# A change to a kernel

A Trainium2 kernel in Tile. Each change is traced through the code before it is run; then its result is given, and at the end why.

## The inputs

From the reference program:

~~~python
D_MODEL = 1024
BATCH = 1
SEQ = 256
DEPTH = 1
HEAD_DIM = 64
MIX_WIDTH = D_MODEL
RWKV_WIDTH = MIX_WIDTH // 2
MOBA_WIDTH = MIX_WIDTH - RWKV_WIDTH
RWKV_HEADS = RWKV_WIDTH // HEAD_DIM
MOBA_HEADS = MOBA_WIDTH // HEAD_DIM
DECAY_LORA = max(32, int(round(1.8 * D_MODEL ** 0.5 / 32)) * 32)
AAA_LORA = max(32, int(round(1.8 * D_MODEL ** 0.5 / 32)) * 32)
GATE_LORA = max(32, int(round(0.6 * D_MODEL ** 0.8 / 32)) * 32)
RWKV_LN_EPS = 64e-5
RWKV_PROJ = 3 * RWKV_WIDTH + DECAY_LORA + AAA_LORA + GATE_LORA
MOBA_PROJ = 3 * MOBA_WIDTH
IN_COLS = RWKV_PROJ + MOBA_PROJ
MOBA_BLOCK = 256
MOBA_TOPK = 3
MOBA_QUERY_CHUNK = 16
N_EXPERTS = 32
TOP_K = 4
D_FF = D_MODEL
SWIGLU_LIMIT = 7.0
SWIGLU_ALPHA = 1.702
EXPERT_ROWS = 128
NORM_EPS = 1e-6
kernel_name = 'hybrid_rwkv7_moba_moe_adaln_block'
~~~

The reference program's inputs, by name, type and shape:

~~~text
x: float32 [1, 256, 1024]
c: float32 [1, 1024]
w_ada: float32 [1, 1024, 6144]
b_ada: float32 [1, 6144]
norm1_g: float32 [1, 1024]
w_in: float32 [1, 1024, 3360]
rwkv_mu: float32 [1, 1824]
rwkv_w0: float32 [1, 512]
rwkv_w_up: float32 [1, 64, 512]
rwkv_a0: float32 [1, 512]
rwkv_a_up: float32 [1, 64, 512]
rwkv_g_up: float32 [1, 160, 512]
rwkv_k_k: float32 [1, 512]
rwkv_k_a: float32 [1, 512]
rwkv_r_k: float32 [1, 8, 64]
rwkv_ln_g: float32 [1, 512]
rwkv_ln_b: float32 [1, 512]
q_norm_g: float32 [1, 64]
k_norm_g: float32 [1, 64]
w_out: float32 [1, 1024, 1024]
norm2_g: float32 [1, 1024]
w_router: float32 [1, 1024, 32]
b_router: float32 [1, 32]
w_gate_up: float32 [1, 32, 1024, 2048]
b_gate_up: float32 [1, 32, 2048]
w_down: float32 [1, 32, 1024, 1024]
b_down: float32 [1, 32, 1024]
~~~

## The kernel

This version passes the check below. Parts that the changes do not touch are left out, as marked.

~~~python
import math
from contextlib import ExitStack
import numpy as np
import concourse.bass as bass
import concourse.tile as tile
from concourse import mybir
from concourse.bass import ds
import concourse._compat as _compat
def _warn_once_fixed(msg, *args, **kwargs):
    kwargs.pop("level", None)
_compat.warn_once_per_call_stack = _warn_once_fixed
_compat.log.warn_once_per_call_stack = _warn_once_fixed
bass.log.warn_once_per_call_stack = _warn_once_fixed
F32 = mybir.dt.float32
I32 = mybir.dt.int32
AF = mybir.ActivationFunctionType
ALU = mybir.AluOpType
AX = mybir.AxisListType
PSUM = bass.MemoryType.PSUM
D = 1024
T = 256
KC = 8
NE = 32
SL = 64
DECAY = math.exp(-0.5)
NORM_EPS = 1e-6
LN_EPS = 64e-5
_CST = {}
def _consts():
    cols = []
    def put(name, a):
        a = np.asarray(a, np.float32)
        _CST[name] = (sum(x.shape[1] for x in cols), a.shape[1])
        cols.append(a)
    p = np.arange(128)
    s = p % 64
    j = np.arange(64)
    put("ident", np.eye(128))
    put("tri", (p[:, None] < p[None, :]))
    put("iota", np.broadcast_to(j[None, :], (128, 64)))
    put("ones", np.ones((128, 1)))
    strict = (s[:, None] < j[None, :]).astype(np.float32)
    incl = (s[:, None] <= j[None, :]).astype(np.float32)
    lo = (p < 64)[:, None]
    put("mgb", np.where(lo, np.hstack([strict, incl]), np.hstack([incl, strict])))
    put("mkg", np.where(lo, np.hstack([incl, strict]), np.hstack([strict, incl])))
    for l in range(1, 6):
        b = 2 ** l
        m = (s[:, None] // (2 * b) == j[None, :] // (2 * b)) & ((s // b) % 2 == 1)[:, None] & ((j // b) % 2 == 0)[None, :]
        put(f"lev{l}", -m.astype(np.float32))
    put("lev0", -((s[:, None] % 2 == 1) & (j[None, :] == s[:, None] - 1)).astype(np.float32))
    put("id64", (s[:, None] == j[None, :]))
    k = np.arange(256)
    d2 = (k[None, :] - 128 - p[:, None]).astype(np.float32)
    d1 = (np.arange(128)[None, :] - p[:, None]).astype(np.float32)
    dd = np.hstack([d2, d1])
    put("dist", np.where(dd > 0, np.float32(-1e30), dd))
    put("reset", np.broadcast_to((k % 64 != 0)[None, :], (128, 256)))
    put("blk", (p[:, None] // 64 == p[None, :] // 64))
    put("blk2", (p[:, None] // 64 == np.arange(2)[None, :]))
    return np.ascontiguousarray(np.hstack(cols))
_CONST = _consts()
NKEEP = 128 + 128 + 64 + 1
NU = 22
_ROWS = {}
_n = 0
for _name, _r in (("c", 8), ("norm1_g", 8), ("norm2_g", 8), ("rwkv_mu", 15), ("rwkv_w0", 4), ("rwkv_a0", 4),
                  ("rwkv_k_k", 4), ("rwkv_k_a", 4), ("rwkv_r_k", 4), ("q_norm_g", 1), ("k_norm_g", 1)):
    _ROWS[_name] = (_n, _r)
    _n += _r
NROW = _n
def body(ctx, tc, cst, x, c, w_ada, b_ada, norm1_g, w_in, rwkv_mu, rwkv_w0, rwkv_w_up, rwkv_a0, rwkv_a_up, rwkv_g_up,
         rwkv_k_k, rwkv_k_a, rwkv_r_k, rwkv_ln_g, rwkv_ln_b, q_norm_g, k_norm_g, w_out, norm2_g, w_router, b_router,
         w_gate_up, b_gate_up, w_down, b_down, out, dbg=None, stop=99):
    nc = tc.nc
    mm = nc.tensor.matmul
    tr = nc.tensor.transpose
    act = nc.scalar.activation
    V = nc.vector
    G = nc.gpsimd
    cp = ctx.enter_context(tc.tile_pool(name="cp", bufs=1))
    up = ctx.enter_context(tc.tile_pool(name="up", bufs=NU))
    sm = ctx.enter_context(tc.tile_pool(name="sm", bufs=2))
    pp = ctx.enter_context(tc.tile_pool(name="pp", bufs=1, space=PSUM))
    def U(name):
        return up.tile([128, 2048], F32, name=name, tag="u")
    def S2(name, dims=None):
        t = sm.tile([128, 512], F32, name=name, tag="s2", bufs=8)
        return t
    def PA(name):
        return pp.tile([128, 2, 512], F32, name=name, tag="A", bufs=2)
    def PB(name):
        return pp.tile([128, 512], F32, name=name, tag="B", bufs=4)
    def dump(name, t):
        if dbg is not None and name in dbg:
            nc.gpsimd.dma_start(out=dbg[name], in_=t)
    def dram(ap, offset, dims):
        return bass.AP(tensor=ap.tensor, offset=ap.offset + offset, ap=dims)
    X = U("X").rearrange("p (t d) -> p t d", t=2)
    for t in range(2):
        nc.sync.dma_start(out=X[:, t, :], in_=x[0, t * 128:(t + 1) * 128, :])
    CK = cp.tile([128, NKEEP], F32, name="cst_k")
    CH = U("cst_h")
    pack = cp.tile([128, 128], F32, name="pack")
    V.memset(pack, 0.0)
    nc.scalar.dma_start(out=CK, in_=cst[:, 0:NKEEP])
    nc.scalar.dma_start(out=CH[:, 0:cst.shape[1] - NKEEP], in_=cst[:, NKEEP:])
    for name, ap in (("c", c), ("norm1_g", norm1_g), ("norm2_g", norm2_g), ("rwkv_mu", rwkv_mu), ("rwkv_w0", rwkv_w0),
                     ("rwkv_a0", rwkv_a0), ("rwkv_k_k", rwkv_k_k), ("rwkv_k_a", rwkv_k_a), ("rwkv_r_k", rwkv_r_k)):
        r0, n = _ROWS[name]
        size = int(np.prod(ap.shape))
        full = size // 128
        nc.scalar.dma_start(out=pack[r0:r0 + full, :], in_=dram(ap, 0, [[128, full], [1, 128]]))
        if size % 128:
            nc.scalar.dma_start(out=pack[r0 + full:r0 + full + 1, 0:size % 128],
                                in_=dram(ap, full * 128, [[128, 1], [1, size % 128]]))
    for name, ap in (("q_norm_g", q_norm_g), ("k_norm_g", k_norm_g)):
        nc.scalar.dma_start(out=pack[_ROWS[name][0]:_ROWS[name][0] + 1, :].rearrange("p (a b) -> p a b", a=2),
                            in_=dram(ap, 0, [[64, 1], [0, 2], [1, 64]]))
    def cc(name, lo=0, n=None):
        o, w = _CST[name]
        b = o + lo
        e = o + (w if n is None else lo + n)
        return CK[:, b:e] if o < NKEEP else CH[:, b - NKEEP:e - NKEEP]
    ident = cc("ident")
    ones = cc("ones")
    plan = []
    def q(name, fills):
        plan.append((name, fills))
    def ada(g, k):
        return lambda t: nc.sync.dma_start(out=t, in_=w_ada[0, k * 128:(k + 1) * 128, g * 2048:(g + 1) * 2048])
    for k in range(KC):
        q(("ada", 0, k), ada(0, k))
    def win(c0, w):
        def f(t):
            nc.sync.dma_start(out=t.rearrange("p (k n) -> p k n", k=KC)[:, :, 0:w],
                              in_=w_in[0, :, c0:c0 + w].rearrange("(k p) n -> p k n", p=128))
        return f
    def winm(c0, h):
        def f(t):
            nc.sync.dma_start(out=t.rearrange("p (k n) -> p k n", k=4),
                              in_=w_in[0, h * 512:(h + 1) * 512, c0:c0 + 512].rearrange("(k p) n -> p k n", p=128))
        return f
    for name, c0 in (("lo", 1536), ("k0", 512), ("k1", 768), ("r0", 0), ("r1", 256), ("v0", 1024), ("v1", 1280)):
        q(("win", name), win(c0, 256))
    for i, name in enumerate("qkv"):
        for h in range(2):
            q(("winm", name, h), winm(1824 + 512 * i, h))
    for g in (1, 2):
        for k in range(KC):
            q(("ada", g, k), ada(g, k))
    def wom(i):
        return lambda t: nc.sync.dma_start(out=t.rearrange("p (k n) -> p k n", k=2),
                                           in_=w_out[0, 512 + 256 * i:768 + 256 * i, :].rearrange("(k p) n -> p k n", p=128))
    def wor(i):
        def f(t):
            for half in range(2):
                hh = 1 - half
                nc.sync.dma_start(
                    out=t[:, half * 1024:(half + 1) * 1024],
                    in_=dram(w_out, (4 * i + hh) * 64 * D, [[128 * D, 2], [D, 64], [1, D]]))
        return f
    for i in range(2):
        q(("wo", "m", i), wom(i))
    for i in range(2):
        q(("wo", "r", i), wor(i))
    def gu(e, k):
        return lambda t: nc.sync.dma_start(out=t, in_=w_gate_up[0, e, k * 128:(k + 1) * 128, :])
    def dn(e, i):
        return lambda t: nc.sync.dma_start(out=t.rearrange("p (k n) -> p k n", k=2),
                                           in_=w_down[0, e, i * 256:(i + 1) * 256, :].rearrange("(k p) n -> p k n", p=128))
    for e in range(NE):
        for k in range(KC):
            q(("gu", e, k), gu(e, k))
        if e:
            for i in range(4):
                q(("dn", e - 1, i), dn(e - 1, i))
    for i in range(4):
        q(("dn", NE - 1, i), dn(NE - 1, i))
    S = {"next": 0, "head": 2, "peak": 2}
    W = {}
    def load_next():
        name, f = plan[S["next"]]
        t = U("w_" + "_".join(str(z) for z in name))
        f(t)
        W[name] = t
        S["next"] += 1
    def pump():
        while S["next"] < len(plan) and len(W) + max(S["head"], S["peak"]) < NU:
            load_next()
    def done(name):
        W.pop(name)
        pump()
    def need(name):
        while name not in W:
            assert len(W) + S["head"] < NU, ("no slot", name)
            load_next()
        return W[name]
    def take(name):
        S["head"] += 1
        assert len(W) + S["head"] <= NU, (name, S, list(W))
        return U(name)
    def drop(n=1, peak=None):
        S["head"] -= n
        if peak is not None:
            S["peak"] = peak
        pump()
    S["peak"] = 16
    pump()
    wm = take("wm")
# ... lines 211 to 215 left out
    nc.scalar.dma_start(out=wg[0:32, 1, :], in_=rwkv_g_up[0, 128:160, :])
    wx = wm[:, 1536:1792].rearrange("p (k n) -> p k n", k=KC)
    nc.scalar.dma_start(out=wx, in_=w_in[0, :, 1792:1824].rearrange("(k p) n -> p k n", p=128))
    lor = take("lor")
# ... lines 220 to 228 left out
    wr = cp.tile([128, KC, NE], F32, name="wr")
    nc.scalar.dma_start(out=wr, in_=w_router[0].rearrange("(k p) n -> p k n", p=128))
    br = cp.tile([128, NE], F32, name="br")
    nc.scalar.dma_start(out=br, in_=dram(b_router, 0, [[0, 128], [1, NE]]))
    bgu = cp.tile([128, 512], F32, name="bgu")
    for i in range(4):
        nc.scalar.dma_start(out=bgu[32 * i:32 * i + 32, :], in_=b_gate_up[0, :, i * 512:(i + 1) * 512])
    pk = PB("pk")
    tr(pk[:, 0:128], pack, ident)
    par = cp.tile([128, 128], F32, name="par")
    V.tensor_copy(par, pk[:, 0:128])
    def pr(name, i=0):
        return par[:, _ROWS[name][0] + i:_ROWS[name][0] + i + 1]
    def prs(name):
        r0, n = _ROWS[name]
        return par[:, r0:r0 + n]
    sc = cp.tile([128, KC], F32, name="sc")
    act(sc, prs("c"), AF.Sigmoid)
    V.tensor_tensor(out=sc, in0=sc, in1=prs("c"), op=ALU.mult)
    omu = cp.tile([128, 15], F32, name="omu")
    V.tensor_scalar(omu, prs("rwkv_mu"), -1.0, 1.0, op0=ALU.mult, op1=ALU.add)
    oka = cp.tile([128, 4], F32, name="oka")
    V.tensor_scalar(oka, prs("rwkv_k_a"), -1.0, 1.0, op0=ALU.mult, op1=ALU.add)
    qg = cp.tile([128, 1], F32, name="qg")
    V.tensor_scalar(qg, pr("q_norm_g"), 0.125, None, op0=ALU.mult)
    mhalf = cp.tile([128, 1], F32, name="mhalf")
    V.memset(mhalf, -0.5)
    def mods(g):
        a = take(f"acc{g}")
        G.memset(a, 0.0)
        nc.scalar.dma_start(out=a[0:1, :], in_=b_ada[0:1, g * 2048:(g + 1) * 2048])
        for k in range(KC):
            w = need(("ada", g, k))
            V.scalar_tensor_tensor(a, w, sc[:, k:k + 1], a, op0=ALU.mult, op1=ALU.add)
            done(("ada", g, k))
        return a
    def columns(a, lo, n, name):
        ps = PB("pcol")
        for i in range(n):
            mm(ps[:, i:i + 1], a[:, lo + i * 128:lo + (i + 1) * 128], ones, start=True, stop=True)
        r = cp.tile([128, n], F32, name=name)
        V.tensor_copy(r, ps[:, 0:n])
        return r
    def rms(t, src, dst):
        ss = sm.tile([128, 2], F32, name="rss")
        act(dst, src, AF.Square, accum_out=ss[:, 0:1])
        V.tensor_scalar(ss[:, 0:1], ss[:, 0:1], 1.0 / D, NORM_EPS, op0=ALU.mult, op1=ALU.add)
        G.tensor_tensor(out=ss[:, 1:2], in0=ss[:, 0:1], in1=mhalf, op=ALU.pow)
        V.tensor_scalar(dst, src, ss[:, 1:2], None, op0=ALU.mult)
    hT = take("hT").rearrange("p (k t) -> p k t", k=KC)
    xn = take("xn").rearrange("p (t d) -> p t d", t=2)
    for t in range(2):
# ... lines 281 to 296 left out
    A1 = cp.tile([128, KC], F32, name="A1")
# ... lines 298 to 305 left out
    def project(dst, lhs, mcol, rows=128, ps=None):
        ps = PB("pj")
        for k in range(KC):
            mm(ps[0:rows, 0:256], lhs(k), hT[:, k, :], start=(k == 0), stop=(k == KC - 1))
        sh = shifts[nsh[0] % 2]
        nsh[0] += 1
        act(sh[0:rows, 1:257], ps[0:rows, 0:256], AF.Copy, scale=pr("rwkv_mu", mcol)[0:rows])
        V.scalar_tensor_tensor(dst, ps[0:rows, 0:256], omu[0:rows, mcol:mcol + 1], sh[0:rows, 0:256], op0=ALU.mult, op1=ALU.add)
    def wv(name):
        return need(("win", name)).rearrange("p (k n) -> p k n", k=KC)
    KR = take("kr").rearrange("p (a b t) -> p a b t", a=2, b=4)
    kraw, r = KR[:, 0], KR[:, 1]
    VS = take("vs").rearrange("p (a b t) -> p a b t", a=2, b=4)
    v, sg = VS[:, 0], VS[:, 1]
    AB = take("ab").rearrange("p (a b t) -> p a b t", a=2, b=4)
# ... lines 321 to 333 left out
        ps = PA("pz")
# ... lines 335 to 344 left out
    CE = take("ce").rearrange("p (a b t) -> p a b t", a=2, b=4)
    cs, En = CE[:, 0], CE[:, 1]
    EB = take("eb").rearrange("p (a b t) -> p a b t", a=2, b=4)
# ... lines 348 to 351 left out
    lbias = cp.tile([128, 1], F32, name="lbias")
    V.memset(lbias, 8.0 * math.log(2.0))
    for i in range(2):
        ps = PB("pn")
# ... lines 356 to 358 left out
        act(o, o, AF.Ln, scale=65536.0)
    for i in range(2):
        o = rn[:, 2 * i:2 * i + 2, :]
        act(o, o, AF.Exp, scale=-0.5, bias=lbias)
# ... lines 363 to 381 left out
    BK = take("bk").rearrange("p (b c a n) -> p b c a n", a=2, b=4, c=4)
    hs = [slice(0, 64), slice(64, 128)]
    KRG = [take(f"krg{h}").rearrange("p (b c n) -> p b c n", b=4, c=4) for h in range(2)]
# ... lines 385 to 392 left out
    V.tensor_tensor(out=kp, in0=kp, in1=kraw, op=ALU.mult)
    V.tensor_tensor(out=aa, in0=aa, in1=kk, op=ALU.mult)
# ... lines 395 to 409 left out
    drk = cp.tile([128, 4, 2], F32, name="drk")
    for p in range(4):
        V.tensor_scalar(drk[:, p, :], cc("blk2"), pr("rwkv_r_k", p), None, op0=ALU.mult)
    dec = cp.tile([128, 4, 4], F32, name="dec")
# ... lines 414 to 418 left out
    bon = cp.tile([128, 4, 4], F32, name="bon")
    ps = PB("pbon")
# ... lines 421 to 428 left out
    BV = take("bv").rearrange("p (a c b n) -> p a c b n", a=2, c=4, b=4)
    bv, ysb = BV[:, 0], BV[:, 1]
    for i in range(2):
        ps = PB("pvt")
# ... lines 433 to 448 left out
    XZ = take("xz").rearrange("p (a n) -> p a n", a=2)
    Xi = XZ[:, 0, :].rearrange("p (b g c n) -> p b g c n", b=4, g=2, c=2)
    Zi = XZ[:, 1, :].rearrange("p (h b n) -> p h b n", h=2, b=8)
    YT = take("yt").rearrange("p (a n) -> p a n", a=2)
    Yi = YT[:, 0, :].rearrange("p (b g h n) -> p b g h n", b=4, g=2, h=2)
    TT = YT[:, 1, :].rearrange("p (b c n) -> p b c n", b=4, c=4)
    GB = take("gb").rearrange("p (b c n) -> p b c n", b=4, c=4)
    SB = take("sb").rearrange("p (b c h n) -> p b c h n", b=4, c=4, h=2)
    for i in range(4):
        ps = PB("pg")
# ... lines 459 to 461 left out
        V.tensor_tensor(out=GB[:, i], in0=ps.rearrange("p (c n) -> p c n", c=4), in1=cc("mgb")[:, None, :].to_broadcast([128, 4, 128]), op=ALU.mult)
    for i in range(2):
        ps = PB("pa0")
# ... lines 465 to 469 left out
        V.tensor_tensor(out=xv, in0=ps.rearrange("p (c n) -> p c n", c=8), in1=cc("lev0")[:, None, :].to_broadcast([128, 8, 64]), op=ALU.mult)
        V.tensor_tensor(out=xv, in0=xv, in1=cc("id64")[:, None, :].to_broadcast([128, 8, 64]), op=ALU.add)
    for i in range(4):
        ps = PB("pg")
# ... lines 474 to 481 left out
        ps = PB("psb")
# ... lines 483 to 486 left out
    def flip():
        for i in range(2):
            ps = PB("pyt")
            for j in range(4):
                p, g = 2 * i + j // 2, j % 2
                tr(ps[:, j * 128:(j + 1) * 128], Xi[:, p, g, :, :].rearrange("p c n -> p (c n)"), ident)
            act(Yi[:, 2 * i:2 * i + 2].rearrange("p b g h n -> p (b g h n)"), ps, AF.Copy)
# ... lines 494 to 520 left out
        ps = PB("ptt")
# ... lines 522 to 539 left out
    for c_ in range(4):
# ... lines 541 to 556 left out
        if c_ < 3:
            pst = PB("pst")
            for p in range(4):
                for hh in range(2):
                    mm(pst[hs[hh], p * 64:p * 64 + 64], SB[:, p, c_, hh, :], RS2[:, p, c_, hh, :], start=True, stop=True)
            for hh in range(2):
                pv = pst[hs[hh], 0:256].rearrange("p (b n) -> p b n", b=4)
                o = RS1[hs[hh], :, c_ + 1, hh, :]
                V.tensor_tensor(out=o, in0=pv, in1=RS1[hs[hh], :, c_, hh, :], op=ALU.add)
                V.tensor_tensor(out=o, in0=o, in1=dec[hs[hh], c_, :, None].to_broadcast([64, 4, 64]), op=ALU.mult)
        for p in range(4):
            for hh in range(2):
                mm(psw[hs[1 - hh], hh, p * 64:p * 64 + 64], GB[hs[hh], p, c_, ro[hh]:ro[hh] + 64], RS2[hs[hh], p, c_, hh, :], start=False, stop=True, skip_group_check=True)
        y = ysb[:, c_]
        act(y[64:128], psw[64:128, 0, 0:256].rearrange("p (b n) -> p b n", b=4), AF.Copy)
        V.tensor_copy(y[0:64], psw[0:64, 1, 0:256].rearrange("p (b n) -> p b n", b=4))
        st = sm.tile([128, 3, 4], F32, name="gst")
        ysq = S2("ysq")[:, 0:256].rearrange("p (b n) -> p b n", b=4)
        V.tensor_reduce(out=st[:, 0, :], in_=y, axis=AX.X, op=ALU.add)
        V.scalar_tensor_tensor(y, st[:, 0, :, None].to_broadcast([128, 4, 64]), -1.0 / 64, y, op0=ALU.mult, op1=ALU.add)
        act(ysq, y, AF.Square)
        V.tensor_reduce(out=st[:, 1, :], in_=ysq, axis=AX.X, op=ALU.add)
        V.tensor_scalar(st[:, 1, :], st[:, 1, :], 1.0 / 64, LN_EPS, op0=ALU.mult, op1=ALU.add)
        G.tensor_tensor(out=st[:, 2, :], in0=st[:, 1, :], in1=mhalf.to_broadcast([128, 4]), op=ALU.pow)
        V.tensor_tensor(out=y, in0=y, in1=st[:, 2, :, None].to_broadcast([128, 4, 64]), op=ALU.mult)
        V.tensor_tensor(out=y, in0=y, in1=lng, op=ALU.mult)
        V.tensor_tensor(out=y, in0=y, in1=bv[:, c_], op=ALU.add)
        ps = PB("pyo")
        for b_ in range(2):
            tr(ps[:, b_ * 128:(b_ + 1) * 128], y[:, 2 * b_:2 * b_ + 2, :].rearrange("p b n -> p (b n)"), ident)
        tok = slice(c_ * 64, c_ * 64 + 64)
        V.tensor_tensor(out=yT[:, :, :, tok], in0=ps[:, 0:256].rearrange("p (b h t) -> p b h t", b=2, h=2), in1=gT[:, :, :, tok], op=ALU.mult)
    dump("yT", yT)
    drop(10, peak=9)
    if stop <= 1:
        return
    QK = take("qk").rearrange("p (a t n) -> p a t n", a=2, t=2)
    MV = take("mv").rearrange("p (a t n) -> p a t n", a=2, t=2)
    vt, msq = MV[:, 0], MV[:, 1]
    QKT = take("qkt").rearrange("p (a b t) -> p a b t", a=2, b=4)
    mst = cp.tile([128, 2, 2, 8], F32, name="mst")
    for i, name in enumerate("qkv"):
        ps = [PB("pm0"), PB("pm1")]
        for k in range(KC):
            w = need(("winm", name, k // 4)).rearrange("p (k n) -> p k n", k=4)
            for t in range(2):
                mm(ps[t], hT[:, k, t * 128:(t + 1) * 128], w[:, k % 4, :], start=(k == 0), stop=(k == KC - 1))
            if k % 4 == 3:
                done(("winm", name, k // 4))
        for t in range(2):
            if i == 2:
                act(vt[:, t, :], ps[t], AF.Copy)
            else:
                act(QK[:, i, t, :], ps[t], AF.Copy)
                act(msq[:, t, :], ps[t], AF.Square)
                V.tensor_reduce(out=mst[:, t, i, :], in_=msq[:, t, :].rearrange("p (h n) -> p h n", h=8), axis=AX.X, op=ALU.add)
                V.tensor_scalar(mst[:, t, i, :], mst[:, t, i, :], 1.0 / 64, NORM_EPS, op0=ALU.mult, op1=ALU.add)
                G.tensor_tensor(out=mst[:, t, i, :], in0=mst[:, t, i, :], in1=mhalf.to_broadcast([128, 8]), op=ALU.pow)
                qv = QK[:, i, t, :].rearrange("p (h n) -> p h n", h=8)
                V.tensor_tensor(out=qv, in0=qv, in1=mst[:, t, i, :, None].to_broadcast([128, 8, 64]), op=ALU.mult)
                pt = PB("pqt")
                for p in range(4):
                    tr(pt[:, p * 128:(p + 1) * 128], QK[:, i, t, p * 128:(p + 1) * 128], ident)
                act(QKT[:, i, :, t * 128:(t + 1) * 128], pt.rearrange("p (b t) -> p b t", b=4), AF.Copy,
                    scale=(qg if i == 0 else pr("k_norm_g")))
    drop(2)
    ym = take("ym").rearrange("p (a b t) -> p a b t", a=2, b=4)[:, 0]
    for p in range(4):
        ps = PA("ps")
        for hh in range(2):
            h = hs[hh]
            mm(ps[:, hh, 0:256], QKT[h, 0, p, 128:256], QKT[h, 1, p, :], start=True, stop=True)
            mm(ps[:, hh, 256:384], QKT[h, 0, p, 0:128], QKT[h, 1, p, 0:128], start=True, stop=True)
        po = PB("po")
        for hh in range(2):
            hd = 2 * p + hh
            pb = S2("prob")
            sm_ = sm.tile([128, 6], F32, name="smx")
            V.scalar_tensor_tensor(pb[:, 0:384], cc("dist"), 2.0 ** -(hd + 1), ps[:, hh, 0:384], op0=ALU.mult, op1=ALU.add)
            for qc, sl_ in enumerate((slice(256, 384), slice(0, 256))):
                V.tensor_reduce(out=sm_[:, qc:qc + 1], in_=pb[:, sl_], axis=AX.X, op=ALU.max)
            V.tensor_scalar(sm_[:, 0:2], sm_[:, 0:2], -1.0, None, op0=ALU.mult)
            for qc, sl_ in enumerate((slice(256, 384), slice(0, 256))):
                act(pb[:, sl_], pb[:, sl_], AF.Exp, bias=sm_[:, qc:qc + 1], accum_out=sm_[:, 2 + qc:3 + qc])
            V.reciprocal(sm_[:, 4:6], sm_[:, 2:4])
            for qc, sl_ in enumerate((slice(256, 384), slice(0, 256))):
                V.tensor_scalar(pb[:, sl_], pb[:, sl_], sm_[:, 4 + qc:5 + qc], None, op0=ALU.mult)
            pt = PB("ppt")
            tr(pt[:, 0:128], pb[:, 256:384], ident)
            tr(pt[:, 128:256], pb[:, 0:128], ident)
            tr(pt[:, 256:384], pb[:, 128:256], ident)
            PT = S2("PT")
            act(PT[:, 0:384], pt[:, 0:384], AF.Copy)
            mm(po[hs[hh], 0:256], vt[:, 0, hd * 64:(hd + 1) * 64], PT[:, 0:256], start=True, stop=False, skip_group_check=True)
            mm(po[hs[hh], 128:256], vt[:, 1, hd * 64:(hd + 1) * 64], PT[:, 256:384], start=False, stop=True, skip_group_check=True)
        V.tensor_copy(ym[:, p, :], po[:, 0:256])
    dump("ym", ym)
    drop(3)
    if stop <= 2:
        return
    a1 = mods(1)
    s2 = columns(a1, 1024, 8, "s2")
    GA = take("ga").rearrange("p (a n) -> p a n", a=2)
    for n in range(2):
        ps = PB("pg1")
        mm(ps, ones.to_broadcast([128, 128]), a1[:, n * 512:(n + 1) * 512], start=True, stop=True)
        act(GA[:, 0, n * 512:(n + 1) * 512], ps, AF.Copy)
    drop(1)
    a2 = mods(2)
    c2 = columns(a2, 0, 8, "c2")
    A2 = cp.tile([128, KC], F32, name="A2")
    V.scalar_tensor_tensor(A2, c2, 1.0, prs("norm2_g"), op0=ALU.add, op1=ALU.mult)
    for n in range(2):
        ps = PB("pg1")
        mm(ps, ones.to_broadcast([128, 128]), a2[:, 1024 + n * 512:1024 + (n + 1) * 512], start=True, stop=True)
        act(GA[:, 1, n * 512:(n + 1) * 512], ps, AF.Copy)
    drop(1)
    g1, g2 = GA[:, 0], GA[:, 1]
    bd = take("bd")[0:32, 0:1024]
    nc.scalar.dma_start(out=bd, in_=b_down[0])
    g2z = cp.tile([128, 512], F32, name="g2z")
    V.tensor_copy(g2z[0:64], g2[0:64, 0:512])
    V.tensor_copy(g2z[64:128], g2[64:128, 512:1024])
    V.tensor_tensor(out=bd, in0=bd, in1=g2[0:32, :], op=ALU.mult)
    def wout(kind, t, lhs):
        for n in range(2):
            ps = PB("pwo")
            for i in range(4):
                w = need(("wo", kind, i // 2)).rearrange("p (k n) -> p k n", k=2)
                mm(ps, lhs(i, t), w[:, i % 2, n * 512:(n + 1) * 512], start=(i == 0), stop=(i == 3))
            ot = S2("ot")
            V.tensor_tensor(out=ot, in0=ps, in1=g1[:, n * 512:(n + 1) * 512], op=ALU.mult)
            xs = X[:, t, n * 512:(n + 1) * 512]
            G.tensor_tensor(out=xs, in0=xs, in1=ot, op=ALU.add)
    for t in range(2):
        wout("m", t, lambda i, t: ym[:, i, t * 128:(t + 1) * 128])
    for i in range(2):
        done(("wo", "m", i))
    for t in range(2):
        wout("r", t, lambda i, t: yT[:, i // 2, i % 2, t * 128:(t + 1) * 128])
    for i in range(2):
        done(("wo", "r", i))
    dump("x1", X)
    drop(2, peak=6)
    xn2 = take("xn2").rearrange("p (t d) -> p t d", t=2)
    h2 = take("h2").rearrange("p (k t) -> p k t", k=KC)
    for t in range(2):
        rms(t, X[:, t, :], xn2[:, t, :])
        for h in range(2):
            ps = PB("pxt2")
            for i in range(4):
                k = h * 4 + i
                tr(ps[:, i * 128:(i + 1) * 128], xn2[:, t, k * 128:(k + 1) * 128], ident)
            for i in range(4):
                k = h * 4 + i
                o = h2[:, k, t * 128:(t + 1) * 128]
                if i % 2:
                    act(o, ps[:, i * 128:(i + 1) * 128], AF.Identity, scale=A2[:, k:k + 1], bias=s2[:, k:k + 1])
                else:
                    V.tensor_scalar(o, ps[:, i * 128:(i + 1) * 128], A2[:, k:k + 1], s2[:, k:k + 1], op0=ALU.mult, op1=ALU.add)
    rt = cp.tile([128, 2, 6, NE], F32, name="rt")
    lg, msk, tmp, wt_, rk = (rt[:, :, i, :] for i in range(5))
    rs_ = cp.tile([128, 2, 16], F32, name="rs_")
    for t in range(2):
        ps = PB("plg")
        for k in range(KC):
            mm(ps[:, 0:NE], h2[:, k, t * 128:(t + 1) * 128], wr[:, k, :], start=(k == 0), stop=(k == KC - 1))
        V.tensor_tensor(out=lg[:, t, :], in0=ps[:, 0:NE], in1=br, op=ALU.add)
        v8 = rs_[:, t, 0:8]
        V.max(out=v8, in_=lg[:, t, :])
        V.tensor_scalar(msk[:, t, :], lg[:, t, :], v8[:, 3:4], None, op0=ALU.is_gt)
        V.tensor_reduce(out=rs_[:, t, 8:9], in_=msk[:, t, :], axis=AX.X, op=ALU.add)
        V.tensor_scalar(rs_[:, t, 9:10], rs_[:, t, 8:9], -1.0, 4.5, op0=ALU.mult, op1=ALU.add)
        V.tensor_scalar(tmp[:, t, :], lg[:, t, :], v8[:, 3:4], None, op0=ALU.is_equal)
        V.tensor_tensor_scan(wt_[:, t, :], ones.to_broadcast([128, NE]), tmp[:, t, :], 0.0, op0=ALU.mult, op1=ALU.add)
        V.tensor_scalar(wt_[:, t, :], wt_[:, t, :], rs_[:, t, 9:10], None, op0=ALU.is_lt)
        V.tensor_tensor(out=tmp[:, t, :], in0=tmp[:, t, :], in1=wt_[:, t, :], op=ALU.mult)
        V.tensor_tensor(out=msk[:, t, :], in0=msk[:, t, :], in1=tmp[:, t, :], op=ALU.add)
        V.tensor_scalar(rs_[:, t, 10:11], v8[:, 0:1], -1.0, None, op0=ALU.mult)
        act(wt_[:, t, :], lg[:, t, :], AF.Exp, bias=rs_[:, t, 10:11])
        V.scalar_tensor_tensor(wt_[:, t, :], wt_[:, t, :], 1.0, msk[:, t, :], op0=ALU.mult, op1=ALU.mult, accum_out=rs_[:, t, 11:12])
        V.reciprocal(rs_[:, t, 12:13], rs_[:, t, 11:12])
        V.tensor_scalar(wt_[:, t, :], wt_[:, t, :], rs_[:, t, 12:13], None, op0=ALU.mult)
        ps = PB("prk")
        if t:
            mm(ps[:, 0:NE], ones.to_broadcast([128, 128]), msk[:, 0, :], start=True, stop=False)
        mm(ps[:, 0:NE], cc("tri"), msk[:, t, :], start=(t == 0), stop=True)
        V.tensor_scalar(rk[:, t, :], ps[:, 0:NE], 1000.0, None, op0=ALU.add)
        V.tensor_tensor(out=rk[:, t, :], in0=rk[:, t, :], in1=msk[:, t, :], op=ALU.mult)
        V.tensor_scalar(rk[:, t, :], rk[:, t, :], -1000.0, None, op0=ALU.add)
        ps = PB("pwt")
        tr(ps[0:NE, 0:128], wt_[:, t, :], ident)
        wT = S2("wT")[0:NE, 0:128]
        V.tensor_copy(wT, ps[0:NE, 0:128])
        for n in range(2):
            ps = PB("pbd")
            mm(ps, wT, bd[:, n * 512:(n + 1) * 512], start=True, stop=True)
            xs = X[:, t, n * 512:(n + 1) * 512]
            V.tensor_tensor(out=xs, in0=ps, in1=xs, op=ALU.add)
    dump("lg", lg)
    dump("wt", wt_)
    dump("rk", rk)
    drop(3, peak=4)
    def gather(es, off, xg_):
        n = len(es)
        oh = S2("oh").rearrange("p (t n) -> p t n", t=2)
        for t in range(2):
            for i, e in enumerate(es):
                V.tensor_scalar(oh[:, t, i * SL:(i + 1) * SL], cc("iota"), float(off), rk[:, t, e:e + 1], op0=ALU.add, op1=ALU.is_equal)
        for k in range(KC):
            ps = PB("pga")
            for t in range(2):
                mm(ps[:, 0:n * SL], xn2[:, t, k * 128:(k + 1) * 128], oh[:, t, 0:n * SL], start=(t == 0), stop=(t == 1))
            if k % 2:
                act(xg_[:, k, 0:n * SL], ps[:, 0:n * SL], AF.Identity, scale=A2[:, k:k + 1], bias=s2[:, k:k + 1])
            else:
                V.tensor_scalar(xg_[:, k, 0:n * SL], ps[:, 0:n * SL], A2[:, k:k + 1], s2[:, k:k + 1], op0=ALU.mult, op1=ALU.add)
    def spread(e, off, ct):
        ps = PB("pct")
        for t in range(2):
            ow = S2("ow")[:, 0:2 * SL].rearrange("p (a n) -> p a n", a=2)
            V.tensor_scalar(ow, cc("iota")[:, None, :].to_broadcast([128, 2, SL]), float(off), rk[:, t, e:e + 1], op0=ALU.add, op1=ALU.is_equal)
            V.tensor_scalar(ow, ow, wt_[:, t, e:e + 1], None, op0=ALU.mult)
            tr(ps[:, t * 128:(t + 1) * 128], ow.rearrange("p a n -> p (a n)"), ident)
        V.tensor_copy(ct, ps[:, 0:256])
    def gate_up(e, xl):
        ps = PA("pgu")
        for a in range(2):
            for h in range(2):
                o = (2 * a + h) * 32 + e
                mm(ps[hs[h], a, :], ident[:, o:o + 1].to_broadcast([128, SL]), bgu, start=True, stop=False, skip_group_check=True)
        for k in range(KC):
            w = need(("gu", e, k))
            for a in range(2):
                for h in range(2):
                    mm(ps[hs[h], a, :], xl(k), w[:, a * 1024 + h * 512:a * 1024 + (h + 1) * 512], start=False, stop=(k == KC - 1), skip_group_check=True)
            done(("gu", e, k))
        gt = S2("gt")
        ut = S2("ut")
        V.tensor_scalar(gt, ps[:, 0, :], 7.0, None, op0=ALU.min)
        V.tensor_scalar(ut, ps[:, 1, :], 7.0, -7.0, op0=ALU.min, op1=ALU.max)
        act(gt, gt, AF.Silu, scale=1.702)
        V.scalar_tensor_tensor(ut, ut, 1.0, gt, op0=ALU.add, op1=ALU.mult)
        return ut
    def down(e, ut):
        pt = PB("pat")
        for f in range(4):
            tr(pt[:, f * 128:(f + 1) * 128], ut[:, f * 128:(f + 1) * 128], ident)
        at = S2("at").rearrange("p (f h s) -> p f h s", f=4, h=2)
        act(at.rearrange("p f h s -> p (f h s)"), pt, AF.Copy, scale=1.0 / 1.702)
        pz = PB("pzd")
        for j in range(KC):
            w = need(("dn", e, j // 2)).rearrange("p (k n) -> p k n", k=2)
            for h in range(2):
                mm(pz[hs[h], :], at[:, j % 4, j // 4, :], w[:, j % 2, h * 512:(h + 1) * 512], start=(j == 0), stop=(j == KC - 1), skip_group_check=True)
            if j % 2:
                done(("dn", e, j // 2))
        z = S2("z")
        V.tensor_tensor(out=z, in0=pz, in1=g2z, op=ALU.mult)
        return z
    def combine(pairs, last=False):
        for t in range(2):
            ps = PA("pcb")
            for i, (ct, z) in enumerate(pairs):
                for h in range(2):
                    mm(ps[:, h, :], ct[hs[h], t * 128:(t + 1) * 128], z[hs[h], :], start=(i == 0), stop=(i == len(pairs) - 1))
            for h in range(2):
                xs = X[:, t, h * 512:(h + 1) * 512]
                V.tensor_tensor(out=xs, in0=ps[:, h, :], in1=xs, op=ALU.add)
                if last:
                    nc.sync.dma_start(out=out[0, t * 128:(t + 1) * 128, h * 512:(h + 1) * 512], in_=xs)
    groups = [[0], [1, 2, 3]] + [list(range(i, i + 4)) for i in range(4, NE, 4)]
    XG = {}
    def prep(g):
        t = take("xg").rearrange("p (k n) -> p k n", k=KC)
        gather(groups[g], 0, t)
        for i, e in enumerate(groups[g]):
            XG[e] = (t, i)
    prep(0)
    todo = []
    pend = None
    for e in range(NE):
        t, i = XG[e]
        ut = gate_up(e, lambda k: t[:, k, i * SL:(i + 1) * SL])
        g = [j for j, x_ in enumerate(groups) if e in x_][0]
        if e == groups[g][-1]:
            drop(1)
        if e == groups[g][0] and g + 1 < len(groups):
            prep(g + 1)
        if pend is not None:
            todo.append((pend[0], pend[1], down(pend[0], pend[2])))
        ct = sm.tile([128, 256], F32, name="ct", bufs=4)
        spread(e, 0, ct)
        if len(todo) == 2:
            combine([(a, b) for _, a, b in todo])
            todo = []
        pend = (e, ct, ut)
    todo.append((pend[0], pend[1], down(pend[0], pend[2])))
    combine([(a, b) for _, a, b in todo], last=True)
_NAMES = ['x', 'c', 'w_ada', 'b_ada', 'norm1_g', 'w_in', 'rwkv_mu', 'rwkv_w0', 'rwkv_w_up', 'rwkv_a0', 'rwkv_a_up',
          'rwkv_g_up', 'rwkv_k_k', 'rwkv_k_a', 'rwkv_r_k', 'rwkv_ln_g', 'rwkv_ln_b', 'q_norm_g', 'k_norm_g', 'w_out',
          'norm2_g', 'w_router', 'b_router', 'w_gate_up', 'b_gate_up', 'w_down', 'b_down']
def kernel(**inputs):
    import concourse.bacc as bacc
    from concourse.bass_utils import run_bass_kernel_spmd
    nc = bacc.Bacc("TRN2", target_bir_lowering=False, num_devices=1)
    arrays = {"in_cst": _CONST}
    for name in _NAMES:
        arrays["in_" + name] = np.ascontiguousarray(inputs[name])
    args = {k[3:]: nc.dram_tensor(k, a.shape, mybir.dt.from_np(a.dtype), kind="ExternalInput").ap() for k, a in arrays.items()}
    out = nc.dram_tensor("out_0", (1, T, D), F32, kind="ExternalOutput").ap()
    with tile.TileContext(nc) as tc, ExitStack() as ctx:
        body(ctx, tc, out=out, **args)
    r = run_bass_kernel_spmd(nc, [arrays], core_ids=[0])
    return r.results[0]["out_0"]
~~~

## The check

Each version is built for the chip and then run in the instruction-level simulator with its race detector on. The run must end, and the outputs must be finite and agree with the reference within bounds. A version can fail by a data race, a semaphore race, a deadlock, NaN or inf, wrong values, a read of memory that it has not written, or a refusal by the build. The simulator fills memory that was never written with NaN and refuses most reads of bytes that still belong to an earlier tile. Tile gives a tile its slot at its first write; tiles of one tag take their slots in the order in which the code first writes them, while other ready work may be reordered; a deadlock over slots is found when the kernel is built. The race detector takes semaphore waits and drains, with what follows from them, as order. Queue order serves between TensorE's matmuls and transposes, except in the row-tile case below; on another engine it does not order a compute instruction's write after an earlier compute instruction's read, whatever the distance. It also counts as data races, when nothing orders them, two engines on one PSUM bank and 32-partition quadrant, reads included; two matmuls from different row tiles of one tiling mode into one bank and quadrant; and two Pool instructions in which different Q7 cores both read or both write the same 16 partitions, the cores being counted from each operand's start partition. A wait on an engine's compute instruction covers its earlier compute instructions. Most reads of SBUF or PSUM bytes last written under another tensor's name are refused, padding included.

## Change 1, to the kernel above

~~~diff
--- before.py
+++ after.py
@@ -37,6 +37,7 @@
     j = np.arange(64)
     put("ident", np.eye(128))
     put("tri", (p[:, None] < p[None, :]))
+    put("pidx", p[:, None])
     put("iota", np.broadcast_to(j[None, :], (128, 64)))
     put("ones", np.ones((128, 1)))
     strict = (s[:, None] < j[None, :]).astype(np.float32)
@@ -60,8 +61,9 @@
     put("blk2", (p[:, None] // 64 == np.arange(2)[None, :]))
     return np.ascontiguousarray(np.hstack(cols))
 _CONST = _consts()
-NKEEP = 128 + 128 + 64 + 1
-NU = 22
+NKEEP = 128 + 128 + 64 + 1 + 1
+NU = 21
+OVER = 4
 _ROWS = {}
 _n = 0
 for _name, _r in (("c", 8), ("norm1_g", 8), ("norm2_g", 8), ("rwkv_mu", 15), ("rwkv_w0", 4), ("rwkv_a0", 4),
@@ -82,6 +84,7 @@
     up = ctx.enter_context(tc.tile_pool(name="up", bufs=NU))
     sm = ctx.enter_context(tc.tile_pool(name="sm", bufs=2))
     pp = ctx.enter_context(tc.tile_pool(name="pp", bufs=1, space=PSUM))
+    ctx.enter_context(tc.manual_schedule())
     def U(name):
         return up.tile([128, 2048], F32, name=name, tag="u")
     def S2(name, dims=None):
@@ -753,44 +756,55 @@
             mm(ps, wT, bd[:, n * 512:(n + 1) * 512], start=True, stop=True)
             xs = X[:, t, n * 512:(n + 1) * 512]
             V.tensor_tensor(out=xs, in0=ps, in1=xs, op=ALU.add)
+    flg = cp.tile([128, 1], I32, name="flg")
+    ps = PB("pcn")
+    for t in range(2):
+        mm(ps[:, 0:NE], ones.to_broadcast([128, 128]), msk[:, t, :], start=(t == 0), stop=(t == 1))
+    V.tensor_reduce(out=rs_[:, 0, 13:14], in_=ps[:, 0:NE], axis=AX.X, op=ALU.max)
+    V.tensor_scalar(rs_[:, 0, 14:15], rs_[:, 0, 13:14], SL + 0.5, None, op0=ALU.is_gt)
+    V.tensor_copy(flg, rs_[:, 0, 14:15])
     dump("lg", lg)
     dump("wt", wt_)
     dump("rk", rk)
-    drop(3, peak=4)
-    def gather(es, off, xg_):
-        n = len(es)
+    drop(3, peak=7)
+    def onehot(o, rank, off):
+        if off:
+            V.tensor_scalar(o, cc("iota"), float(off), rank, op0=ALU.add, op1=ALU.is_equal)
+        else:
+            V.tensor_scalar(o, cc("iota"), rank, None, op0=ALU.is_equal)
+    def gather(ranks, off, xg_):
+        n = len(ranks) * SL
         oh = S2("oh").rearrange("p (t n) -> p t n", t=2)
         for t in range(2):
-            for i, e in enumerate(es):
-                V.tensor_scalar(oh[:, t, i * SL:(i + 1) * SL], cc("iota"), float(off), rk[:, t, e:e + 1], op0=ALU.add, op1=ALU.is_equal)
+            for i, rank in enumerate(ranks):
+                onehot(oh[:, t, i * SL:(i + 1) * SL], rank[t], off)
         for k in range(KC):
             ps = PB("pga")
             for t in range(2):
-                mm(ps[:, 0:n * SL], xn2[:, t, k * 128:(k + 1) * 128], oh[:, t, 0:n * SL], start=(t == 0), stop=(t == 1))
+                mm(ps[:, 0:n], xn2[:, t, k * 128:(k + 1) * 128], oh[:, t, 0:n], start=(t == 0), stop=(t == 1))
             if k % 2:
-                act(xg_[:, k, 0:n * SL], ps[:, 0:n * SL], AF.Identity, scale=A2[:, k:k + 1], bias=s2[:, k:k + 1])
+                act(xg_[:, k, 0:n], ps[:, 0:n], AF.Identity, scale=A2[:, k:k + 1], bias=s2[:, k:k + 1])
             else:
-                V.tensor_scalar(xg_[:, k, 0:n * SL], ps[:, 0:n * SL], A2[:, k:k + 1], s2[:, k:k + 1], op0=ALU.mult, op1=ALU.add)
-    def spread(e, off, ct):
+                V.tensor_scalar(xg_[:, k, 0:n], ps[:, 0:n], A2[:, k:k + 1], s2[:, k:k + 1], op0=ALU.mult, op1=ALU.add)
+    def spread(rank, weight, off, ct):
         ps = PB("pct")
         for t in range(2):
-            ow = S2("ow")[:, 0:2 * SL].rearrange("p (a n) -> p a n", a=2)
-            V.tensor_scalar(ow, cc("iota")[:, None, :].to_broadcast([128, 2, SL]), float(off), rk[:, t, e:e + 1], op0=ALU.add, op1=ALU.is_equal)
-            V.tensor_scalar(ow, ow, wt_[:, t, e:e + 1], None, op0=ALU.mult)
-            tr(ps[:, t * 128:(t + 1) * 128], ow.rearrange("p a n -> p (a n)"), ident)
+            ow = S2("ow")
+            onehot(ow[:, 0:SL], rank[t], off)
+            V.tensor_scalar(ow[:, 128:256].rearrange("p (a n) -> p a n", a=2), ow[:, None, 0:SL].to_broadcast([128, 2, SL]), weight[t], None, op0=ALU.mult)
+            tr(ps[:, t * 128:(t + 1) * 128], ow[:, 128:256], ident)
         V.tensor_copy(ct, ps[:, 0:256])
-    def gate_up(e, xl):
+    def gate_up(sel, xl, wk, free):
         ps = PA("pgu")
         for a in range(2):
             for h in range(2):
-                o = (2 * a + h) * 32 + e
-                mm(ps[hs[h], a, :], ident[:, o:o + 1].to_broadcast([128, SL]), bgu, start=True, stop=False, skip_group_check=True)
+                mm(ps[hs[h], a, :], sel(2 * a + h), bgu, start=True, stop=False, skip_group_check=True)
         for k in range(KC):
-            w = need(("gu", e, k))
+            w = wk(k)
             for a in range(2):
                 for h in range(2):
                     mm(ps[hs[h], a, :], xl(k), w[:, a * 1024 + h * 512:a * 1024 + (h + 1) * 512], start=False, stop=(k == KC - 1), skip_group_check=True)
-            done(("gu", e, k))
+            free(k)
         gt = S2("gt")
         ut = S2("ut")
         V.tensor_scalar(gt, ps[:, 0, :], 7.0, None, op0=ALU.min)
@@ -798,7 +812,7 @@
         act(gt, gt, AF.Silu, scale=1.702)
         V.scalar_tensor_tensor(ut, ut, 1.0, gt, op0=ALU.add, op1=ALU.mult)
         return ut
-    def down(e, ut):
+    def down(ut, wk, free):
         pt = PB("pat")
         for f in range(4):
             tr(pt[:, f * 128:(f + 1) * 128], ut[:, f * 128:(f + 1) * 128], ident)
@@ -806,11 +820,10 @@
         act(at.rearrange("p f h s -> p (f h s)"), pt, AF.Copy, scale=1.0 / 1.702)
         pz = PB("pzd")
         for j in range(KC):
-            w = need(("dn", e, j // 2)).rearrange("p (k n) -> p k n", k=2)
+            w = wk(j)
             for h in range(2):
-                mm(pz[hs[h], :], at[:, j % 4, j // 4, :], w[:, j % 2, h * 512:(h + 1) * 512], start=(j == 0), stop=(j == KC - 1), skip_group_check=True)
-            if j % 2:
-                done(("dn", e, j // 2))
+                mm(pz[hs[h], :], at[:, j % 4, j // 4, :], w[:, h * 512:(h + 1) * 512], start=(j == 0), stop=(j == KC - 1), skip_group_check=True)
+            free(j)
         z = S2("z")
         V.tensor_tensor(out=z, in0=pz, in1=g2z, op=ALU.mult)
         return z
@@ -825,34 +838,85 @@
                 V.tensor_tensor(out=xs, in0=ps[:, h, :], in1=xs, op=ALU.add)
                 if last:
                     nc.sync.dma_start(out=out[0, t * 128:(t + 1) * 128, h * 512:(h + 1) * 512], in_=xs)
+    def overflow():
+        xg_ = take("ovx").rearrange("p (k n) -> p k n", k=KC)
+        wt2 = [take("ovw0"), take("ovw1")]
+        ov = cp.tile([128, 48], F32, name="ov")
+        ct = cp.tile([128, 256], F32, name="ovct")
+        flag = nc.values_load(flg[0:1, 0:1], min_val=0, max_val=1)
+        with tc.If(flag > 0):
+            cnt = ov[:, 0:1]
+            V.memset(cnt, 0.0)
+            with tc.For_i(0, NE, 1) as e:
+                rank = [ov[:, 1 + t:2 + t] for t in range(2)]
+                weight = [ov[:, 3 + t:4 + t] for t in range(2)]
+                eq = ov[:, 8:40]
+                V.tensor_scalar(eq, cc("iota")[:, 0:NE], cnt, None, op0=ALU.is_equal)
+                for t in range(2):
+                    junk = S2("junk")
+                    V.scalar_tensor_tensor(junk[:, 0:NE], rk[:, t, :], 1.0, eq, op0=ALU.mult, op1=ALU.mult, accum_out=rank[t])
+                    V.scalar_tensor_tensor(junk[:, NE:2 * NE], wt_[:, t, :], 1.0, eq, op0=ALU.mult, op1=ALU.mult, accum_out=weight[t])
+                bs = S2("bs").rearrange("p (i n) -> p i n", i=4)
+                for i in range(4):
+                    V.tensor_scalar(ov[:, 40:41], cnt, float(32 * i), None, op0=ALU.add)
+                    V.tensor_scalar(bs[:, i, 0:1], cc("pidx"), ov[:, 40:41], None, op0=ALU.is_equal)
+                for off in range(SL, T, SL):
+                    gather([rank], off, xg_)
+                    spread(rank, weight, off, ct)
+                    def wk(k):
+                        w = wt2[k % 2]
+                        nc.sync.dma_start(out=w, in_=w_gate_up[0, ds(e, 1), k * 128:(k + 1) * 128, :].rearrange("a p n -> (a p) n"))
+                        return w
+                    def wd(j):
+                        w = wt2[(j // 2) % 2].rearrange("p (k n) -> p k n", k=2)
+                        if j % 2 == 0:
+                            nc.sync.dma_start(out=w, in_=w_down[0, ds(e, 1), j * 128:(j + 2) * 128, :].rearrange("a (k p) n -> p (a k) n", p=128))
+                        return w[:, j % 2]
+                    ut = gate_up(lambda i: bs[:, i, 0:1].to_broadcast([128, SL]), lambda k: xg_[:, k, 0:SL], wk, lambda k: None)
+                    combine([(ct, down(ut, wd, lambda j: None))])
+                V.tensor_scalar(cnt, cnt, 1.0, None, op0=ALU.add)
+        drop(3, peak=4)
     groups = [[0], [1, 2, 3]] + [list(range(i, i + 4)) for i in range(4, NE, 4)]
     XG = {}
+    def ranks(e):
+        return [rk[:, t, e:e + 1] for t in range(2)]
     def prep(g):
         t = take("xg").rearrange("p (k n) -> p k n", k=KC)
-        gather(groups[g], 0, t)
+        gather([ranks(e) for e in groups[g]], 0, t)
         for i, e in enumerate(groups[g]):
-            XG[e] = (t, i)
+            XG[e] = (t, i, g)
+    def run_down(e, ct, ut):
+        def wd(j):
+            return need(("dn", e, j // 2)).rearrange("p (k n) -> p k n", k=2)[:, j % 2]
+        def free(j):
+            if j % 2:
+                done(("dn", e, j // 2))
+        return ct, down(ut, wd, free)
     prep(0)
     todo = []
     pend = None
     for e in range(NE):
-        t, i = XG[e]
-        ut = gate_up(e, lambda k: t[:, k, i * SL:(i + 1) * SL])
-        g = [j for j, x_ in enumerate(groups) if e in x_][0]
+        t, i, g = XG[e]
+        def sel(b):
+            o = b * 32 + e
+            return ident[:, o:o + 1].to_broadcast([128, SL])
+        ut = gate_up(sel, lambda k: t[:, k, i * SL:(i + 1) * SL], lambda k: need(("gu", e, k)), lambda k: done(("gu", e, k)))
         if e == groups[g][-1]:
             drop(1)
         if e == groups[g][0] and g + 1 < len(groups):
             prep(g + 1)
         if pend is not None:
-            todo.append((pend[0], pend[1], down(pend[0], pend[2])))
+            todo.append(run_down(*pend))
         ct = sm.tile([128, 256], F32, name="ct", bufs=4)
-        spread(e, 0, ct)
+        spread(ranks(e), [wt_[:, t_, e:e + 1] for t_ in range(2)], 0, ct)
         if len(todo) == 2:
-            combine([(a, b) for _, a, b in todo])
+            combine(todo)
             todo = []
         pend = (e, ct, ut)
-    todo.append((pend[0], pend[1], down(pend[0], pend[2])))
-    combine([(a, b) for _, a, b in todo], last=True)
+        if e == OVER:
+            overflow()
+    todo.append(run_down(*pend))
+    combine(todo, last=True)
 _NAMES = ['x', 'c', 'w_ada', 'b_ada', 'norm1_g', 'w_in', 'rwkv_mu', 'rwkv_w0', 'rwkv_w_up', 'rwkv_a0', 'rwkv_a_up',
           'rwkv_g_up', 'rwkv_k_k', 'rwkv_k_a', 'rwkv_r_k', 'rwkv_ln_g', 'rwkv_ln_b', 'q_norm_g', 'k_norm_g', 'w_out',
           'norm2_g', 'w_router', 'b_router', 'w_gate_up', 'b_gate_up', 'w_down', 'b_down']
~~~

### Trace

1. Hunks in order.
 - `put("pidx", ...)` adds a one-column constant between `tri` and `iota`.
 - `NKEEP` gains 1, `NU` goes from 22 to 21, and `OVER = 4` is new.
 - `tc.manual_schedule()` is entered.
 - `flg` (I32) and a `pcn` bank (tag B) are added, with `rs_` columns 13 and 14. The later drop has `peak=7`.
 - `onehot`, `gather`, `spread`, `gate_up` and `down` take operands or callbacks instead of `e`; `spread` uses `ow` columns 0:64 and 128:256.
 - `overflow()` adds three `u` tiles, `ov`, `ovct`, a `values_load`, a `tc.If` and a `tc.For_i`.
 - The main loop gets `ranks`, `run_down` and a call at `e == OVER`.

2. Constants. The kept columns are ident 128, tri 128, pidx 1, iota 64 and ones 1, which is 322. `NKEEP = 128 + 128 + 64 + 1 + 1` is 322. The rest is mgb 128, mkg 128, lev1 to lev5 320, lev0 64, id64 64, dist 384, reset 256, blk 128 and blk2 2, or 1474 columns, within the 2048 of `cst_h`. `cc` picks CK for offsets below 322, so `pidx` (256), `iota` (257) and `ones` (321) stay in CK after `cst_h` is dropped.

3. Space. One `u` slot of 8192 bytes per partition goes. The additions are `flg` 4, `ov` 192, `ovct` 1024 and CK 4 bytes, before padding. The total shrinks.

4. Do the slot counts hold at 21? In the first phase `S["peak"] = 16` lets W reach 5 instead of 6, so a head of 16 still fits: 5 + 16 = 21. Some takes and drops there are left out, so that head cannot be recounted.
 - After `drop(10, peak=9)` the tiles still used below are X, CH, hT and yT, if the hidden drops match. Three takes give 7, `drop(2)` gives 5, `ym` 6, `drop(3)` 3.
 - Then a1 and GA reach 5, and with drops, a2 and bd the head is 5. `drop(2, peak=6)` gives 3, and xn2 and h2 give 5.
 - With peak 6, W is at most 15.

5. MoE phase. `drop(3, peak=7)` leaves X and xn2, so head is 2. W may still be 15, but pump adds only while `len(W) + 7 < 21`, so it settles at 14. `prep(0)` gives head 3. At e=0 the drop and `prep(1)` give 3. At e=1 `prep(2)` gives 4, e=3 drops to 3, and e=4 with `prep(3)` gives 4. Overflow then takes three: 14 + 7 = 21, and `assert len(W) + S["head"] <= NU` holds exactly. `drop(3, peak=4)` afterwards lets W rise to 17, with those loads written after the If.

6. Can program order starve a tag? On entering overflow, e=2 combined experts 0 and 1, e=3 left one entry, and e=4 made two and combined them. Only `pend` (one `ut` and one `ct`) crosses the block. Inside, each pass uses `junk`, `bs`, `oh`, `ow`, `gt`, `ut`, `at` and `z`. `bs` lives through all three offsets, the others end early, so with the pending `ut` at most about five of eight s2 slots are live. In the main loop `ct` has at most three live of four.

7. PSUM tags. `pcn` is one B bank, read by `tensor_reduce` and done. In overflow `pga`, `pct`, `pat` and `pzd` are short-lived B tiles; `pgu` and `pcb` use A with two slots. `combine` keeps row tile h on bank h through `ps[:, h, :]`, so different row tiles do not share a bank and quadrant. In `gate_up` and `down` the contraction is 128 rows and h picks output quadrants only.

8. Flag. `msk` of both token halves is summed by a ones matmul, so every partition holds the 32 counts. The max is compared with 64.5 and copied to I32, giving 0 or 1. All operands are VectorE-legal with one PSUM input. Columns 13 and 14 of `rs_` were unused before. `flg` is written before `nc.values_load(flg[0:1, 0:1], ...)` reads it, and Tile derives that wait.

9. Is the branch taken? 256 tokens with top 4 of 32 give a mean of 32 rows per expert. The earlier version handled only `off=0`, 64 slots, and passed, so counts above 64 are not expected and flag should be 0. The body must still build.

10. Body values. `eq` compares iota 0 to 31 with `cnt`, and `accum_out` sums `rk*eq` into `rank[t]`, the same form the router uses for its weight sum. Unselected ranks are -1000 and never match an offset. `bs[:, i]` is a one-hot of partition 32·i + cnt, and `bgu` row 32·i + e holds that bias slice, matching `sel(2 * a + h)`. Offsets 64, 128 and 192 cover the remaining rows. `ov` columns 0, 1–2, 3–4, 8–39 and 40 are disjoint, each written before it is read.

11. DMA shapes. Gate-up: `[1, 128, 2048]` becomes `[128, 2048]`, matching `w`. Down: rows j·128 to (j+2)·128 become `[128, 2, 1024]`, matching the rearranged tile. Merging the size-1 axis `a` has a stride that is not contiguous with its neighbour, but a count of 1 makes it irrelevant in principle; the builder's handling is not printed. Alternate tiles `wt2[k % 2]` are rewritten two trips later, a WAR that Tile tracks.

12. `spread`. `onehot` writes columns 0:64, and the next op reads only those, broadcast twice, into 128:256. The transpose reads 128:256 only, so no unwritten byte is read. At `off=0` the `onehot` form `tensor_scalar(o, iota, rank, None, is_equal)` matches a form already used with `v8`.

13. Callbacks. `down` takes `w = wk(j)` of shape `[128, 1024]` and slices `h * 512`, equal to the old `w[:, j % 2, ...]`. `free(j)` calls `done` on odd j only. The lambdas over `t`, `i` and `e` run inside the call, so late binding does no harm. The last `combine(todo, last=True)` covers experts 30 and 31: pairs close at even e, e=30 closes 28 and 29, e=31 adds 30, and the tail adds 31.

14. Skipped-branch effects. `ovx`, `ovw0` and `ovw1` are written and read only inside the If, so skipping leaves no unwritten read; X simply keeps its value. Waits that later loads need on those slots fall under Tile's semaphores. How manual scheduling interacts with If is not settled here.

15. Weighing. No fault is found in values, slots or PSUM. The riskiest new access is the slot demand at e=4, closed by the `drop(3, peak=7)` reservation giving 14 + 7 = 21. Remaining risk lies in builder handling of the dynamic block and of program-order scheduling in parts left out. A pass is forecast.

Verdict before the run: it passes the check (chance of passing: 70 in 100).

### Result

The version deadlocked.

~~~text
DeadlockException: Deadlock detected!
Tile junk_2830 (needed by I-2815, BassTileConditionalBlock from kernel.py::847) is waiting for a slot of tag 's2' of pool 'sm' (bufs=8); only 1 of that tag's slots is held (by ut_2690), but this control-flow block can't start until as many are free as its body uses.
If the tiles on a line above must be live at the same time, raise bufs= for their tag or give some of them another tag.
  line 932, in kernel: with tile.TileContext(nc) as tc, ExitStack() as ctx:
~~~

## Trying a fix

The message says that the conditional block of `overflow()` cannot start: `junk_2830` waits for tag `s2`, of whose 8 slots `ut_2690` holds one. The block claims all the slots that its body uses before it starts. One held of 8 leaves 7, so the body's claim must be 8; its 24 `s2` tiles (2 `junk`, 1 `bs`, 7 per offset) evidently pass through every slot, although few are live together. The held `ut` is expert 4's, kept in `pend = (e, ct, ut)` and read only by `run_down` at e=5, after the block. The added `overflow()` call set this off. No `s2` tile may cross the block. More `bufs` might only widen the claim. Running `down` alone would leave `z` held, so `combine` must run as well. Tags `A`, `B` and `u` show no such crossing excess.

~~~diff
--- before.py
+++ after.py
@@ -915,4 +915,8 @@
         pend = (e, ct, ut)
         if e == OVER:
+            todo.append(run_down(*pend))
+            combine(todo)
+            todo = []
+            pend = None
             overflow()
     todo.append(run_down(*pend))
~~~

Expert 4 is finished before the block, so none of the 8 `s2` slots is held. Its `dn` weights are already among the 14 loaded: `gu` 5, `dn` 4, two of `gu` 6. Pumping restores 14, and 14 + 4 + 3 is 21. Later pairs close at odd e, 31 closes experts 29 and 30, and the tail handles 31 alone. The exact `u` fit and the dynamic loop, hidden until now, are the main risks. Chance of passing: 77 in 100.

The patched version passed the check.

The pass confirms that finishing expert 4 before `overflow()` lets the block start, without reducing the body's use. It does not show that the branch ran; the patched version was not run on a chip. The fault is cured. Given up, flag set or not, is the overlap of expert 4's `down` with expert 5's `gate_up`, and `combine` is called 17 times outside the block instead of 16. A separate tag for the pending `ut`, with the body's own kept on the shared one, was not tried.

## Why change 1 failed

The rule that decides the case is the message's own: a control-flow block "can't start until as many are free as its body uses". Demand on entry counts, together with what outside code still holds, not peak liveness inside. Before the change no printed line opened such a block, so a `ut` kept in `pend` took one slot while each later tile could wait singly for an earlier one to be freed.

On a chip. The build stops while the instructions are being ordered, so no program exists and nothing reaches a chip.

The trace in hindsight. Step 6 went wrong. It saw that "Only `pend` (one `ut` and one `ct`) crosses the block", then closed with "at most about five of eight s2 slots are live". That count assumes that each tile in the block can wait for its own slot while the outer `ut` keeps one. The test is the body's demand on entry plus the outside holders against `bufs=8`. The `S2` calls that give the body its 24 tiles, and `pend = (e, ct, ut)` standing just above the call of `overflow()`, were both printed.

Step 14 turned to how manual scheduling meets the If, yet step 15 left that as residual risk. Step 15 repeated the error of step 6 in "No fault is found in values, slots or PSUM", and put the danger in the `u` slots. The sum 14 + 7 = 21 was correct there, and the patched version still relies on it, but it concerned another tag.

To carry over. When a control-flow block is inserted between a tile's write and its later read, add for each pool tag the slots the body uses to those held across the block by tiles that the body does not use, and compare with `bufs`; peak liveness within the body is not enough.
